# A change to a kernel

A Trainium2 kernel in raw Bass. Each change is traced through the code before it is run; then its result is given, and at the end why.

## The inputs

From the reference program:

~~~python
D_MODEL = 1024
BATCH = 1
SEQ = 256
DEPTH = 2
N_MIXERS = 4
F32 = jnp.float32
ROPE_THETA = 10000.0
DEEPNORM_ALPHA = (2.0 * DEPTH) ** 0.25
DEEPNORM_BETA = (8.0 * DEPTH) ** -0.25
LN_EPS = 1e-5
NEG_INF = -1e30
D_FF = ((8 * D_MODEL + 3 * 256 - 1) // (3 * 256)) * 256
RWKV_HEAD_DIM = 64
RWKV_HEADS = D_MODEL // RWKV_HEAD_DIM
RWKV_LORA_DECAY = 64
RWKV_LORA_ICLR = 64
RWKV_LORA_GATE = 128
RWKV_GN_EPS = 64e-5
GDN_HEAD_DIM = 128
GDN_HEADS = D_MODEL // GDN_HEAD_DIM
GDN_CONV = 4
GDN_CHUNK = 64
GDN_QKV = 3 * GDN_HEADS * GDN_HEAD_DIM
GDN_PROJ = 4 * GDN_HEADS * GDN_HEAD_DIM + 2 * GDN_HEADS
DIFF_HEADS = 8
DIFF_HEAD_DIM = D_MODEL // (2 * DIFF_HEADS)
ATTN_Q_BLOCK = 128
SWA_HEAD_DIM = 64
SWA_Q_HEADS = D_MODEL // SWA_HEAD_DIM
SWA_KV_HEADS = SWA_Q_HEADS // 8
SWA_WINDOW = 128
SWA_QKV = (SWA_Q_HEADS + 2 * SWA_KV_HEADS) * SWA_HEAD_DIM
N_META = 16
BLOCK = 128
SSD_HEADS = 8
SSD_HEAD_DIM = 64
SSD_D = SSD_HEADS * SSD_HEAD_DIM
SSD_GROUPS = 2
SSD_STATE = 64
def setup_inputs(seed=0):
    out = dict(first_inputs(seed))
    for name, value in second_inputs(seed + 1).items():
        if name != "x":
            out[name + "_2"] = value
    return out
def setup_inputs(seed=0):
    import zlib
    import numpy as np
    out = dict(_drawn_inputs(seed))
    spreads = {}
    factors = {'rwkv_w1': 8.0,
     'rwkv_w2': 8.0,
     'rwkv_a0': 5.752,
     'rwkv_k_k': 4.178,
     'rwkv_gn_g': 8.0,
     'rwkv_gn_b': 8.0,
     'gdn_norm_g': 8.0,
     'conv_b_2': 6.205,
     'd_skip_2': 8.0,
     'ssd_norm_g_2': 7.804,
     'fox_f_b_2': 27.984,
     'mla_q_norm_g_2': 8.0,
     'mla_kv_norm_g_2': 8.0}
    for name, (base, spread) in spreads.items():
        noise = np.random.default_rng([zlib.crc32(name.encode()), seed]).standard_normal(out[name].shape)
        drawn = base * np.exp(spread * noise) if base else spread * noise
        out[name] = jnp.asarray(drawn.astype(out[name].dtype))
    for name, factor in factors.items():
        out[name] = (out[name] * factor).astype(out[name].dtype)
    return out
~~~

## The kernel

This version passes the check below. Parts that the changes do not touch are left out, as marked.

~~~python
from contextlib import ExitStack
import numpy as np
import concourse.bass as bass
from concourse import mybir
ALU = mybir.AluOpType
ACT = mybir.ActivationFunctionType
F32 = mybir.dt.float32
F32R = mybir.dt.float32r
AX_X = mybir.AxisListType.X
P = 128
D = 1024
DT = D // P
SEQ = 256
META = 16
TALL = META + SEQ
DEPTH = 2
ALPHA = (2.0 * DEPTH) ** 0.25
# ... lines 18 to 23 stand in the diff
EPS_LN = 1e-5
NEG = -1e30
DECAY_SCALE = float(np.exp(-0.5))
BANKS = 8
PIECES = [(0, 1), (0, 0)] + [(0, q) for q in range(2, 6)] + [(1, q) for q in range(6)]
FIRST = 2
PROJECTION_PIECES = 3
PIECE_SLABS = 4
ADA_SLABS = len(PIECES) * PIECE_SLABS
PROJ_SLABS = 14
def _dense(name, layer, n_tiles, k_tiles):
    return [(name, layer, n, k) for n in range(n_tiles) for k in range(k_tiles)]
def _first_four(tiles, k_tiles):
    return [(*tile, k) for k in range(k_tiles) for tile in tiles]
def ffn_first(gate, up, layer, up0):
    return [(gate, layer, 0), (up, layer, up0), (gate, layer, 1), (up, layer, up0 + 1)]
def manifest():
    m = []
    def whole_slab():
        while len(m) % BLOCKS:
            m.append(("pad", 0, 0, 0))
    m += _dense("rwkv_k", 0, 8, 8)
    m += _dense("w1a1", 0, 1, 8)
    m += _dense("w2a2", 0, 8, 1)
    m += _dense("rwkv_r", 0, 8, 8)
    m += _dense("rwkv_v", 0, 8, 8)
    m += _dense("g1", 0, 1, 8)
    m += _dense("g2", 0, 8, 1)
    m += _dense("rwkv_out", 0, 8, 8)
    whole_slab()
    m += _first_four(ffn_first("ffn_in", "ffn_in", 0, FT), 8)
    for n in range(2, FT):
        m += [("ffn_in", 0, n, k) for k in range(8)] + [("ffn_in", 0, FT + n, k) for k in range(8)]
    m += _dense("ffn_out", 0, 8, FT)
    m += _first_four([("gdn_in", 0, n) for n in range(4)], 8)
    m += [("gdn_ba", 0, 0, 0)]
    m += _dense("gdn_in", 0, 32, 8)[32:]
    whole_slab()
    m += _dense("gdn_out", 0, 8, 8)
    whole_slab()
    m += _first_four(ffn_first("ffn_in", "ffn_in", 1, FT), 8)
    for n in range(2, FT):
        m += [("ffn_in", 1, n, k) for k in range(8)] + [("ffn_in", 1, FT + n, k) for k in range(8)]
    m += _dense("ffn_out", 1, 8, FT)
    for i in range(DEPTH):
        for f in (1, 2):
            whole_slab()
            m += _first_four(ffn_first(f"gate{f}", f"up{f}", i, 0), 8)
            for n in range(2, FT):
                m += [(f"gate{f}", i, n, k) for k in range(8)] + [(f"up{f}", i, n, k) for k in range(8)]
            m += _dense(f"down{f}", i, 8, FT)
            if f == 1:
                m += _first_four([("mix_in", i, n) for n in range(4)], 8)
                m += [("dtf", i, 0, 0)]
                m += _dense("mix_in", i, 19, 8)[32:]
                m += _dense("kr", i, 2, 8)
                whole_slab()
                m += _dense("uq", i, 4, 2)
                m += _dense("ukv", i, 4, 1)
                m += _dense("mix_out", i, 8, 8)
    return m
SPLIT = ("gdn_ba", "gdn_in", "dtf", "mix_in", "kr", "ffn_in", "ffn_out", "gate1", "up1", "down1", "gate2", "up2", "down2")
def split_slabs(m):
    return [s for s in range(-(-len(m) // BLOCKS)) if m[s * BLOCKS][0] in SPLIT]
STAGES = ("ffn", "gdn", "ffn", "ffn", "mixer", "ffn", "ffn", "mixer", "ffn")
STAGE_SLABS = {"ffn": FT * 24 // BLOCKS, "gdn": -(-(1 + 32 * 8) // BLOCKS), "mixer": -(-(1 + 21 * 8) // BLOCKS)}
STAGE_AT = [sum(STAGE_SLABS[x] for x in STAGES[:n]) for n in range(len(STAGES) + 1)]
HIGH_SLOT = {"ffn": 5, "gdn": 7, "mixer": 8}
def low_by_vector_engine(q):
    n = max(i for i in range(len(STAGES)) if STAGE_AT[i] <= q)
    return STAGES[n] == "ffn" and HIGHS <= q - STAGE_AT[n] < HIGHS + FT
def param_columns():
    cols, at = {}, 0
    def add(name, n):
        nonlocal at
        cols[name] = at
        at += n
    for i in range(DEPTH):
        add(f"ada_b{i}", 48)
        for s in range(2):
# ... lines 104 to 189 left out
def first_and_second_block(nc, stream, ada, params, consts, xin, cin, meta, out):
    M = manifest()
    HL = split_slabs(M)
    assert len(HL) == STAGE_AT[-1]
# ... lines 194 to 196 left out
    with ExitStack() as ctx:
# ... lines 198 to 202 left out
        high_at = ring_at + 4 * RING * BLOCKS * P
        arena_at = high_at + 4 * HIGHS * BLOCKS * P
# ... lines 205 to 208 left out
        ring = over("ring", [P, RING, BLOCKS, P], F32, ring_at)
        ring_low = over("ring_low", [P, RING, BLOCKS, P], F32R, ring_at)
        high = over("high", [P, HIGHS, BLOCKS, P], F32R, high_at)
        ada_ring = over("ada_ring", [P, HIGHS, 2, D], F32, high_at)
# ... lines 213 to 215 left out
        hidden_parts = {n: over(f"hidden_{n}", [P, FT, TALL], F32R, arena_at + slot_ * DT * tile_bytes)
                        for n, slot_ in (("high", 2), ("low", 6))}
# ... lines 218 to 238 left out
        slab_loaded = [sem(f"slab_loaded{s}") for s in range(RING)]
        slab_used = sem("slab_used")
        inputs_loaded, cond_loaded, consts_loaded = sem("inputs_loaded"), sem("cond_loaded"), sem("consts_loaded")
        ada_loaded = [sem(f"ada_loaded{n}") for n in range(HIGHS)]
# ... lines 243 to 246 left out
        low_by_gpsimd, low_by_vector = sem("weights_low_by_gpsimd"), sem("weights_low_by_vector")
# ... lines 248 to 310 left out
        def hidden_high(f, T):
            return hidden_parts["high"][:, f, 0:T]
# ... lines 313 to 362 left out
        def tokens_of(tau, cc):
            return slice(P * tau + 64 * cc, P * tau + 64 * cc + 64)
        def half_rows(h):
            return slice(64 * h, 64 * h + 64)
        def xview(T):
            return TALL - T
        norm_of = {"mixer": 0, "ffn": 1}
        block = ctx.enter_context(nc.Block())
        @block.sync
        def _(sp):
            slabs = -(-len(M) // BLOCKS)
            def ada_slab(a):
                if a >= HIGHS:
                    sp.wait_ge(ada_used, a - HIGHS + 1)
                sp.dma_start(ada_ring[:, a % HIGHS], ada[a]).then_inc(ada_loaded[a % HIGHS], 16)
            def slab(s):
                if s >= RING:
                    sp.wait_ge(slab_used, s - RING + 1)
                sp.dma_start(ring[:, s % RING], stream[s]).then_inc(slab_loaded[s % RING], 16)
            sp.dma_start(cond[:, :], cin).then_inc(cond_loaded, 16)
            for a in range(HIGHS):
                ada_slab(a)
            for dst, src in ((par[:, :], params), (arena[:, XAS, :, META:TALL], xin), (arena[:, US, :, 0:META], meta)):
                sp.dma_start(dst, src).then_inc(inputs_loaded, 16)
            for a in range(HIGHS, FIRST * PIECE_SLABS):
                ada_slab(a)
            slab(0)
            sp.dma_start(con[:, 0:CC["_late"]], consts[:, 0:CC["_late"]]).then_inc(consts_loaded, 16)
            sp.dma_start(masks, consts[:, CC["_n"]:CC["_all"]]).then_inc(masks_loaded, 16)
            for s in range(1, RING):
                slab(s)
            for s in range(RING, PROJ_SLABS + RING):
                slab(s)
                if s - RING < PROJECTION_PIECES * PIECE_SLABS:
                    ada_slab(FIRST * PIECE_SLABS + s - RING)
            for a in range((FIRST + PROJECTION_PIECES) * PIECE_SLABS, ADA_SLABS):
                ada_slab(a)
            sp.wait_ge(scratch_done, 1)
            sp.dma_start(late, consts[:, CC["_late"]:CC["_n"]]).then_inc(late_loaded, 16)
            for s in range(PROJ_SLABS + RING, slabs):
                slab(s)
            for half in range(2):
                js = slice(4 * half, 4 * half + 4)
                sp.wait_ge(output_ready, 4 * half + 4)
                sp.dma_start(out[:, js], arena[:, US, js, META:TALL]).then_inc(stored, 16)
            sp.wait_ge(stored, 32)
        @block.tensor
        def _(eng):
            pe = Counts()
            prev = [None] * BANKS
            at, owed, given_back = [0], [], [0]
            def freed(b):
                r = prev[b] or "vector"
                n = pe.nth(free[r][b], 1 if prev[b] else 0)
                prev[b] = None
                return free[r][b], n
            def mm(o, l, r, start=True, stop_=True, hold=False):
                ins = nc.tensor.matmul(o, l, r, start=start, stop=stop_, skip_group_check=True)
                if owed and not hold:
                    ins.then_inc(owed.pop(0), 1)
                return ins
            def transpose_to(o, x, rows=P, hold=False):
                ins = nc.tensor.transpose(o, x, con[0:rows, CC["ident"]:CC["ident"] + rows])
                if owed and not hold:
                    ins.then_inc(owed.pop(0), 1)
                return ins
            def closing(b, reader):
                prev[b] = reader
                return full[reader][b]
            def told(b, reader):
                return full[reader][b]
            def left(s):
                owed.extend([slab_used] * (s - given_back[0]))
                given_back[0] = s
            def w(key):
                while M[at[0]][0] == "pad":
                    at[0] += 1
                n = at[0]
                assert M[n] == key, (M[n], key)
                s = n // BLOCKS
                if n % BLOCKS == 0:
                    eng.wait_ge(slab_loaded[s % RING], 16 * (s // RING + 1))
                    left(s)
                at[0] += 1
                return ring[:, s % RING, n % BLOCKS, :]
            def split_block(key):
                while M[at[0]][0] == "pad":
                    at[0] += 1
                n = at[0]
# ... lines 452 to 463 stand in the diff
            def by_parts(o, w_high, w_low, x_high, x_low, first, last, signal=None):
                mm(o, w_high, x_high, first, False)
                mm(o, w_low, x_high, False, False)
                m = mm(o, w_high, x_low, False, last, hold=last and signal is not None)
                if last and signal is not None:
                    m.then_inc(signal, 1)
            def split_product(o, key, x_high, x_low, first, last, signal=None):
                w_high, w_low = split_block(key)
                by_parts(o, w_high, w_low, x_high, x_low, first, last, signal)
            def first_four(stage, tiles, T, signals):
                for b in range(4):
                    eng.wait_ge(*freed(b))
                for k in range(DT):
                    eng.wait_ge(input_high_ready, pe.nth(input_high_ready))
                    blocks = [split_block((*tile, k)) for tile in tiles]
                    x_high, x_low = input_high(stage, k, T), input_rest(k, T)
                    for b, (w_high, w_low) in enumerate(blocks):
                        mm(bank[b][:, 0:T], w_high, x_high, k == 0, False)
                        mm(bank[b][:, 0:T], w_low, x_high, False, False)
                    eng.wait_ge(input_low, pe.nth(input_low))
                    for b, (w_high, w_low) in enumerate(blocks):
                        m = mm(bank[b][:, 0:T], w_high, x_low, False, k == DT - 1, hold=k == DT - 1)
                        if k == DT - 1:
                            m.then_inc(signals[b], 1)
            def project_by_parts(stage, name, layer, n_tiles, T, banks, reader, n0=0, freed_by=None):
                for n in range(n_tiles):
                    b = banks[n % len(banks)]
                    eng.wait_ge(*freed(b))
                    for k in range(DT):
                        split_product(bank[b][:, 0:T], (name, layer, n0 + n, k), input_high(stage, k, T),
                                      input_rest(k, T), k == 0, k == DT - 1, closing(b, reader))
                    prev[b] = freed_by or reader
            def project(name, layer, n_tiles, k_tiles, rhs, T, banks, reader, n0=0, ready=None, final=False, freed_by=None):
                for n in range(n_tiles):
                    b = banks[n % len(banks)]
                    eng.wait_ge(*freed(b))
                    for k in range(k_tiles):
                        if n == 0 and ready is not None:
                            eng.wait_ge(ready, pe.nth(ready))
                        m = mm(bank[b][:, 0:T], w((name, layer, n0 + n, k)), rhs(k), k == 0,
                               k == k_tiles - 1, hold=k == k_tiles - 1)
                        if k == k_tiles - 1:
                            m.then_inc(closing(b, reader), 1)
                    prev[b] = freed_by or reader
                if final:
                    prev[b] = None
            resid = {"base": 0, "got": 0}
            def residual(n):
                while resid["got"] < n:
                    eng.wait_ge(resid_ready, pe.nth(resid_ready))
                    resid["got"] += 1
            def shift(T):
                for b in (1, 2, 3):
                    eng.wait_ge(*freed(b))
                mm(bank[3][:, 0:T], cm("half_mean"), x_sums(0, T), True, True, hold=True).then_inc(told(3, "vector"), 1)
            def early_mean(T):
                residual(7)
                eng.wait_ge(*freed(4))
                mm(bank[4][:, 0:T], cm("mean"), x_sums(0, T), True, False)
                mm(bank[4][:, 0:T], cm("mean"), x_sums(1, T), False, False)
            def out_projection(name, layer, k_tiles, rhs, T, n0=0, in_pairs=None):
                resid["got"] = 0
                for n in range(DT):
                    b = 6 + n % 2
                    eng.wait_ge(*freed(b))
                    residual(n - 1)
                    if n == 5:
                        shift(T)
                    for k in range(k_tiles):
                        if n == 7 and k == 5:
                            early_mean(T)
                        if n == 0 and k % 2 == 0 and in_pairs is not None:
                            eng.wait_ge(in_pairs, pe.nth(in_pairs))
                        m = mm(bank[b][:, 0:T], w((name, layer, n, k)), rhs(k), k == 0, k == k_tiles - 1,
                               hold=k == k_tiles - 1)
                        if k == k_tiles - 1:
                            m.then_inc(full["vector"][b], 1)
            def norm(T):
                t0 = xview(T)
                eng.wait_ge(*freed(5))
# ... lines 544 to 549 left out
            def ffn(name_g, name_u, name_d, layer, T, up0):
# ... lines 551 to 588 left out
                left(at[0] // BLOCKS)
# ... lines 590 to 613 left out
            def stream_slab(a):
# ... lines 615 to 617 left out
                eng.wait_ge(ada_loaded[a % HIGHS], 16 * (a // HIGHS + 1))
                if q == 0:
                    eng.wait_ge(*freed(6))
                for k in range(2):
                    for h in range(2):
                        o = 64 * k + 32 * h
                        m = mm(bank[6][o:o + 32, 0:512], CONDS[:, 2 * q + k], ada_ring[:, a % HIGHS, k, 512 * h:512 * h + 512],
# ... lines 625 to 653 left out
            for k in range(8):
                wk = ring[:, ((at[0] - 8 + k) // BLOCKS) % RING, (at[0] - 8 + k) % BLOCKS, :]
# ... lines 656 to 920 left out
            for k in range(8):
                c = slice(16 * k, 16 * k + 8)
                by_parts(bank[4][0:8, 0:SEQ], w_high[:, c], w_low[:, c], input_high("gdn", k, SEQ),
                         input_rest(k, SEQ), k == 0, k == 7, told(4, "scalar"))
            for k in range(8):
                c = slice(16 * k + 8, 16 * k + 16)
# ... lines 927 to 950 left out
            left(-(-at[0] // BLOCKS))
# ... lines 952 to 965 left out
            for p in range(2):
# ... lines 967 to 1032 left out
                for c in range(4):
                    tau, cc = c // 2, c % 2
                    rows, ts = half_rows(cc), slice(64 * c, 64 * c + 64)
# ... lines 1036 to 1079 left out
            def mixer(l):
# ... lines 1081 to 1084 left out
                for k in range(8):
                    c = slice(12 * k, 12 * k + 12)
# ... lines 1087 to 1100 left out
                left(-(-at[0] // BLOCKS))
# ... lines 1102 to 1243 left out
        def _(eng):
# ... lines 1245 to 1268 left out
            def weights_high(q):
                s = HL[q]
                eng.wait_ge(slab_loaded[s % RING], 16 * (s // RING + 1))
                if q >= HIGHS:
                    eng.wait_ge(slab_used, HL[q - HIGHS] + 1)
                act(high[:, q % HIGHS], ring[:, s % RING], ACT.Copy).then_inc(a.sig(high_ready), 1)
            def scaled(a_slab):
                at = a_slab % HIGHS
                eng.wait_ge(ada_loaded[at], 16 * (a_slab // HIGHS + 1))
# ... lines 1278 to 1451 left out
            for n in range(24):
# ... lines 1453 to 1462 left out
                if n % 2 == 0:
                    weights_high(STAGE_AT[1] + HIGHS + n // 2)
            na.preload_act_table_set("natural_log_exp_and_others")
            for c in range(4):
                t = slice(64 * c, 64 * c + 64)
# ... lines 1468 to 1479 left out
            for n in range(24, 32):
# ... lines 1481 to 1483 left out
                if n % 2 == 0 and HIGHS + n // 2 < STAGE_SLABS["gdn"]:
                    weights_high(STAGE_AT[1] + HIGHS + n // 2)
# ... lines 1486 to 1539 left out
            def mixer(l):
                weights_high(STAGE_AT[4 + 3 * l] + 2)
                eng.wait_ge(v2a, a.nth(v2a))
                for n in range(6):
# ... lines 1544 to 1551 left out
                    if n % 2 == 0:
                        weights_high(STAGE_AT[4 + 3 * l] + HIGHS + n // 2)
                for n in range(13):
# ... lines 1555 to 1559 left out
                    elif n < 6:
                        for e in range(2):
                            act(tl(7, 2 * (n - 4) + e, T), src, ACT.Copy, scale=cm("half_fox", 1, e)).then_inc(a.sig(free["scalar"][b] if e else astep), 1)
                    elif n < 10:
# ... lines 1564 to 1566 left out
                    if n % 2 == 0 and HIGHS + (n + 6) // 2 < STAGE_SLABS["mixer"]:
                        weights_high(STAGE_AT[4 + 3 * l] + HIGHS + (n + 6) // 2)
# ... lines 1569 to 1641 left out
        def _(eng):
# ... lines 1643 to 1736 left out
            def weights_low(q):
                eng.wait_ge(high_ready, q + 1)
                nv.tensor_tensor(ring_low[:, HL[q] % RING], ring[:, HL[q] % RING], high[:, q % HIGHS].bitcast(F32),
                                 ALU.subtract).then_inc(low_by_vector, 1)
            def ffn(n, T):
                q0 = STAGE_AT[n]
                weights_low(q0 + HIGHS)
                for f in range(FT):
# ... lines 1745 to 1757 left out
                    if f < FT - 1:
                        weights_low(q0 + HIGHS + 1 + f)
            def modulation(n, b):
                i, q = PIECES[n]
                at = slice(8 * q, 8 * q + 8)
# ... lines 1763 to 1778 left out
            for n in range(FIRST):
                for k in range(DT):
                    a = PIECE_SLABS * n + k // 2
                    w_k = ada_ring[:, a % HIGHS, k % 2]
                    if k % 2 == 0:
                        eng.wait_ge(ada_loaded[a % HIGHS], 16 * (a // HIGHS + 1))
# ... lines 1785 to 2036 left out
            def decay_rows():
# ... lines 2038 to 2041 left out
                for c in range(4):
                    cs = slice(64 * c, 64 * c + 64)
# ... lines 2044 to 2211 left out
                            nv.tensor_scalar(EE[0:sn, h, PK[i]:PK[i] + T - s0], bank[b][0:sn, s0:T], decay_col(i, h, sn), 0.0,
                                             ALU.add, ALU.min).then_inc(v.sig(sloped if i == 2 else vstep), 1)
                def weighted(j):
                    eng.wait_ge(decays_ready, v.nth(decays_ready))
                    x = EE[:, 2 * j:2 * j + 2]
                    nv.tensor_tensor(x, x, CB[:, j // 2].unsqueeze(1).to_broadcast([P, 2, 432]), ALU.mult).then_inc(v.sig(decayed), 1)
                def masked(h):
                    if h >= 4:
                        eng.wait_ge(probs_turned, 8 * l + h - 3)
                    for i, (q0, qn) in enumerate(QT):
                        kn, b = q0 + qn, 2 * (h % 2) + i // 2
                        if i != 1:
                            eng.wait_ge(full_for_vector[b], v.nth(full_for_vector[b]))
                        nv.tensor_tensor_reduce(out=prob(h)[0:qn, i, 0:kn], in0=bank[b][0:qn, (0, P, 0)[i]:(0, P, 0)[i] + kn],
                                                in1=cm("hidden_keys", kn, HIDDEN[i], qn), scale=-1.0, scalar=3e38, op0=ALU.add,
                                                op1=ALU.min, accum_out=least(h, i, qn)).then_inc(v.sig(logits_masked), 1)
                def finish(h):
                    eng.wait_ge(a2v, v.nth(a2v, 3))
                    sums = cols[:, 16 + 4 * (h % 4):19 + 4 * (h % 4)]
                    nv.reciprocal(sums, sums).then_inc(v.sig(vstep), 1)
                    eng.wait_ge(*v.last)
                    for i, (q0, qn) in enumerate(QT):
                        x = prob(h)[0:qn, i, 0:q0 + qn]
                        nv.tensor_scalar(x, x, total(h, i, qn), None, ALU.mult).then_inc(v.sig(probs_ready if i == 2 else vstep), 1)
                nv.memset(EE[:, :, 416:432], 0.0).then_inc(v.sig(vstep), 1)
                eng.wait_ge(*v.last)
                slopes(0)
                slopes(1)
                weighted(0)
                masked(0)
                masked(1)
                slopes(2)
                weighted(1)
                ssd_out(l, 0)
                slopes(3)
                weighted(2)
                ssd_out(l, 1)
                masked(2)
                weighted(3)
                masked(3)
                ssd_out(l, 2)
                ssd_out(l, 3)
                finish(0)
                finish(1)
                for g in range(2):
                    eng.wait_ge(full_for_vector[6 + g], v.nth(full_for_vector[6 + g]))
                    nv.tensor_scalar(small[:, g, 0:T], bank[6 + g][:, 0:T], 1.0 / 256, EPS_LN, ALU.mult, ALU.add).then_inc(v.sig(free["vector"][6 + g]), 1)
                nv.memset(cols[:, 59:60], 0.0).then_inc(v.sig(v2a), 1)
                for h in range(2, 6):
                    finish(h)
                    masked(h + 2)
                finish(6)
                finish(7)
                eng.wait_ge(a2v, v.nth(a2v))
                for j in range(4):
                    nv.scalar_tensor_tensor(out=tl(US, j, T), in0=tl(US, j, T), scalar=pc(f"ssd_g{l}", j),
                                                 in1=small[:, j // 2, 0:T], op0=ALU.mult, op1=ALU.mult).then_inc(v.sig(v2p if j == 3 else vstep), 1)
            def ssd_out(l, j):
                b = 6 + j % 2
                eng.wait_ge(full_for_vector[b], v.nth(full_for_vector[b]))
                nv.scalar_tensor_tensor(out=tl(US, j, T), in0=tl(2, j, T), scalar=pc(f"dskip{l}", j), in1=bank[b][:, 0:T],
                                             op0=ALU.mult, op1=ALU.add).then_inc(v.sig(free["vector"][b]), 1)
                eng.wait_ge(*v.last)
                nv.tensor_tensor(tl(US, j, T), tl(US, j, T), tl(3, j, T), ALU.mult).then_inc(v.sig(v2a if j == 3 else vstep), 1)
            for l in range(DEPTH):
                ffn(3 + 3 * l, T)
                residual(T, scale=0.5)
                norm(4 + 3 * l, T)
                mixer(l)
                Tm = after_mixer(l)
                residual(Tm)
                norm(5 + 3 * l, Tm)
                ffn(5 + 3 * l, Tm)
                residual(Tm, scale=0.5)
                norm(6 + 3 * l, Tm)
        @block.gpsimd
        def _(eng):
            g = Counts()
            g.sent[ada_used] = FIRST * PIECE_SLABS
            def rest(out, whole, part, signal):
# ... lines 2292 to 2298 stand in the diff
                for half, js in ((0, (1, 2, 3)), (1, (5, 6))):
                    s_ = x_sums(half, T)
                    for j in js:
                        if j > 4 * half + 1:
                            eng.wait_ge(*g.last)
                        first = tl(XAS, 4 * half, T, t0) if j == 4 * half + 1 else s_
                        ng.tensor_tensor(s_, first, tl(XAS, j, T, t0), ALU.add).then_inc(g.sig(sums_ready if j == 6 else pool_step), 1)
            def stage(n, T, To):
                q0 = STAGE_AT[n]
                weights_low(q0)
                weights_low(q0 + 1)
                eng.wait_ge(input_low, g.nth(input_low, DT))
                weights_low(q0 + 2)
                base_sums(To)
                if STAGES[n] == "ffn":
                    for f in range(FT):
                        eng.wait_ge(hidden_ready, g.nth(hidden_ready))
                        rest(hidden_rest(f, T), tl(6 + f // DT, f % DT, T), hidden_high(f, T).bitcast(F32), hidden_low)
                for q in range(q0 + HIGHS, STAGE_AT[n + 1]):
                    if not low_by_vector_engine(q):
                        weights_low(q)
            eng.wait_ge(ada_used, FIRST * PIECE_SLABS)
            for n in range(FIRST, FIRST + PROJECTION_PIECES):
                for k in range(DT):
                    a = PIECE_SLABS * n + k // 2
                    w_k = ada_ring[:, a % HIGHS, k % 2]
                    eng.wait_ge(ada_scaled, g.nth(ada_scaled))
                    if k:
                        if k > 1:
                            eng.wait_ge(*g.last)
                        ng.tensor_tensor(acc[:, n % 2], acc[:, n % 2], w_k, ALU.add).then_inc(g.sig(ada_used if k % 2 else pool_step), 1)
                eng.wait_ge(*g.last)
                ng.tensor_copy(acc[:, n % 2, 0:1], acc[:, n % 2, 0:1]).then_inc(later_piece, 1)
            eng.wait_ge(piece_summed, len(PIECES))
            base_sums(SEQ)
            for n in range(len(STAGES)):
                if n == 3:
                    eng.wait_ge(a2g, 1)
                    rest(input_parts["low"][:, :, 0:META], arena[:, US, :, 0:META],
                         input_parts["ffn"][:, :, 0:META].bitcast(F32), meta_low)
                stage(n, stage_tokens(n), stage_tokens(min(n + 1, len(STAGES) - 1)) if STAGES[n] == "mixer" else stage_tokens(n))
def _pack_stream(x):
    def padded(a, rows=P, width=P):
        full = np.zeros((rows, width), np.float32)
        full[: a.shape[0], : a.shape[1]] = a
        return full
    rk = x["rwkv_w_rkv"][0]
    gin = x["gdn_w_in"][0]
    dense = {
        ("rwkv_r", 0): rk[0], ("rwkv_k", 0): rk[1], ("rwkv_v", 0): rk[2],
        ("w1a1", 0): np.concatenate([x["rwkv_w1"][0], x["rwkv_a1"][0]], 1),
        ("w2a2", 0): np.concatenate([x["rwkv_w2"][0], x["rwkv_a2"][0]], 0),
        ("g1", 0): x["rwkv_g1"][0], ("g2", 0): x["rwkv_g2"][0], ("rwkv_out", 0): x["rwkv_w_out"][0],
        ("gdn_in", 0): gin[:, : 4 * D], ("gdn_out", 0): x["gdn_w_out"][0],
        ("gdn_ba", 0): np.concatenate([gin[P * k:P * k + P, 4 * D:] for k in range(8)], 1),
    }
    for i in range(DEPTH):
        dense["ffn_in", i], dense["ffn_out", i] = x["ffn_w_in"][i], x["ffn_w_out"][i]
        for f in (1, 2):
            dense[f"gate{f}", i] = x[f"ffn{f}_w_gate_2"][i]
            dense[f"up{f}", i] = x[f"ffn{f}_w_up_2"][i]
            dense[f"down{f}", i] = x[f"ffn{f}_w_down_2"][i]
        wi = x["w_in_2"][i]
        z, xbc, dt_, fq, fk, fv, f_, cq, ckv, kr = np.split(wi, np.cumsum([512, 768, 8, 256, 256, 256, 4, 256, 128]), 1)
        dense["mix_in", i] = np.concatenate([xbc, z, fq, fk, fv, cq, ckv], 1)
        dtf = np.concatenate([dt_, f_], 1)
        dense["dtf", i] = padded(np.concatenate([dtf[P * k:P * k + P] for k in range(8)], 1))
        swapped = np.concatenate([kr[:, 16:], kr[:, :16]], 1)
        dense["kr", i] = np.concatenate([np.tile(kr, (1, 4)), np.tile(swapped, (1, 4))], 1)
        uq = x["mla_w_uq_2"][i].reshape(256, 4, 96)
        rope = uq[:, :, 64:]
        dense["uq", i] = np.concatenate(
            [uq[:, :, :64].reshape(256, 256), rope.reshape(256, P),
             np.concatenate([rope[:, :, 16:], rope[:, :, :16]], 2).reshape(256, P)], 1)
        ukv = x["mla_w_ukv_2"][i].reshape(P, 4, 128)
        dense["ukv", i] = np.concatenate([ukv[:, :, :64].reshape(P, 256), ukv[:, :, 64:].reshape(P, 256)], 1)
        dense["mix_out", i] = x["w_out_2"][i]
    m = manifest()
    out = np.zeros((-(-len(m) // BLOCKS), P, BLOCKS, P), np.float32)
    for at, (name, layer, n, k) in enumerate(m):
        if name == "pad":
            continue
        out[at // BLOCKS, :, at % BLOCKS] = dense[name, layer][P * k:P * k + P, P * n:P * n + P]
# ... lines 2382 to 2443 left out
~~~

## The check

Each version is built for the chip and then run in the instruction-level simulator with its race detector on. The run must end, and the outputs must be finite and agree with the reference within bounds. A version can fail by a data race, a semaphore race, a deadlock, NaN or inf, wrong values, a read of memory that it has not written, or a refusal by the build. The simulator fills memory that was never written with NaN and refuses most reads of bytes that still belong to an earlier tile. The race detector takes semaphore waits and drains, with what follows from them, as order. Queue order serves between TensorE's matmuls and transposes, except in the row-tile case below; on another engine it does not order a compute instruction's write after an earlier compute instruction's read, whatever the distance. It also counts as data races, when nothing orders them, two engines on one PSUM bank and 32-partition quadrant, reads included; two matmuls from different row tiles of one tiling mode into one bank and quadrant; and two Pool instructions in which different Q7 cores both read or both write the same 16 partitions, the cores being counted from each operand's start partition. A wait on an engine's compute instruction covers its earlier compute instructions. Most reads of SBUF or PSUM bytes last written under another tensor's name are refused, padding included.

## Change 1, to the kernel above

~~~diff
--- before.py
+++ after.py
@@ -18,6 +18,7 @@
 FF = 2816
 FT = FF // P
 BLOCKS = 16
+QUARTER = BLOCKS // 4
 RING = 5
 HIGHS = 3
 SLOTS = 10
@@ -452,12 +453,13 @@
                 assert M[n] == key, (M[n], key)
                 s = n // BLOCKS
                 q = HL.index(s)
+                by_vector = sum(low_by_vector_engine(x) for x in range(q + 1))
+                if low_by_vector_engine(q):
+                    if n % BLOCKS == 0:
+                        eng.wait_ge(low_by_vector, by_vector)
+                elif n % QUARTER == 0:
+                    eng.wait_ge(low_by_gpsimd, 4 * (q - by_vector) + n % BLOCKS // QUARTER + 1)
                 if n % BLOCKS == 0:
-                    by_vector = sum(low_by_vector_engine(x) for x in range(q + 1))
-                    if low_by_vector_engine(q):
-                        eng.wait_ge(low_by_vector, by_vector)
-                    else:
-                        eng.wait_ge(low_by_gpsimd, q + 1 - by_vector)
                     left(s)
                 at[0] += 1
                 return high[:, q % HIGHS, n % BLOCKS, :], ring_low[:, s % RING, n % BLOCKS, :]
@@ -2292,7 +2294,10 @@
                 ng.tensor_tensor(out, whole, part, ALU.subtract).then_inc(signal, 1)
             def weights_low(q):
                 eng.wait_ge(high_ready, q + 1)
-                rest(ring_low[:, HL[q] % RING], ring[:, HL[q] % RING], high[:, q % HIGHS].bitcast(F32), low_by_gpsimd)
+                for part in range(4):
+                    of = slice(QUARTER * part, QUARTER * part + QUARTER)
+                    rest(ring_low[:, HL[q] % RING, of], ring[:, HL[q] % RING, of], high[:, q % HIGHS, of].bitcast(F32),
+                         low_by_gpsimd)
             def base_sums(T):
                 t0 = xview(T)
                 eng.wait_ge(base_ready, g.nth(base_ready))
~~~

### Trace

1. The diff, hunk by hunk.
 - Constants: `QUARTER = BLOCKS // 4`, which is 4.
 - `split_block` on the tensor engine: a vector-made slab is still awaited at its first block. A Pool-made slab is awaited at every fourth block, on `low_by_gpsimd`, with a count in quarters. `left(s)` stays at block 0.
 - `weights_low` on gpsimd: one subtraction over 16 blocks becomes four over 4 blocks each. They touch `ring_low`, `ring`, `high` and `low_by_gpsimd`, which rises by 4 a slab.

2. Are the new Pool operands legal, and do they cover the slab? `of` takes 0:4, 4:8, 8:12 and 12:16, so together they are the old range. Each `ring_low[:, slot, of]` is [128, 4, 128] in SBUF, with dim 0 over all partitions. The dtypes and the `bitcast(F32)` are as before. The quarters write disjoint bytes, and each Q7 core keeps its own 16 partitions, so two successive quarters share nothing across cores. `eng.wait_ge(high_ready, q + 1)` stands before all four. ACT raises `high_ready` only after waiting on `slab_loaded`, so both reads are ordered after their writers. This closes.

3. Is the count right? For a Pool slab, `by_vector` counts vector slabs up to q and excludes q itself. `q - by_vector` is therefore the number of earlier Pool slabs.
 - In stage 0, q = 0 and blocks 0, 4, 8, 12 wait for 1, 2, 3, 4.
 - At q = 2 they wait for 9 to 12.
 - Vector slabs run from q = 3 to 24 (`HIGHS <= q - STAGE_AT[n] < HIGHS + FT`, FT = 22). At q = 25, `by_vector` is 22 and three slabs precede, so the wait is for 13 to 16.

 Pool issues the same slabs in increasing q, four increments each. Every increment comes from one engine, so the count has one meaning. Total: six ffn stages of 11, plus 17, plus 2 × 11, is 105 slabs and a final value of 420. The arithmetic closes.

4. Can a block be read in a quarter whose first block was skipped? `split_block` advances one block at a time, except for the pad loop. `whole_slab()` ends pads at a multiple of 16, so the first block after them has n % 16 = 0. `first_four` takes 4 blocks per k, exactly one quarter. `gdn_ba` follows 32 blocks, so it opens a slab and its quarter 0 is awaited. Each block read has its own quarter awaited. This closes for reads of `w_low`.

5. Does handing a slab back still follow the end of Pool's work on it? The old wait at block 0 covered Pool's entire subtraction, whatever number of blocks was then used. The new waits cover only quarters that contain a used block. For a full slab, block 12 brings the wait for quarter 3, and `left(s)` comes at the next slab, so all four are covered. An ffn stage has 22 × 24 = 528 blocks, 33 whole slabs, so it closes there. A partly filled last slab remains to be tested.

6. Slab numbers for gdn. The rwkv part has 64 + 8 + 8 + 64 + 64 + 8 + 8 + 64 = 288 blocks, slabs 0 to 17. Stage 0 takes slabs 18 to 50, q = 0 to 32. The gdn part has 32 + 1 + 224 = 257 blocks, so 17 slabs: 51 to 67, q = 33 to 49. The last, slab 67, holds one real block and 15 pads. `whole_slab()` after it starts `gdn_out` at slab 68.

7. What is awaited for slab 67? At q = 49, `by_vector` is 22, so 27 Pool slabs precede (11 + 16). The block at n % 16 = 0 waits `low_by_gpsimd >= 4 * 27 + 0 + 1 = 109`. No `split_block` call falls at blocks 4, 8 or 12 of this slab, since those are pads. Increments 110, 111 and 112 have no waiter here. Pool's quarters 1, 2 and 3 of slab 67 may still be running, each reading `ring` and `high` and writing `ring_low` in ring slot 67 % 5 = 2.

8. When is slot 2 reused? After the gdn projections stands `left(-(-at[0] // BLOCKS))`. It rounds up, so slab 67 is handed back and `slab_used` rises to 68 on a following matmul. SP has `sp.wait_ge(slab_used, s - RING + 1)`: slab 72 needs 68, and 72 % 5 = 2. The DMA `ring[:, s % RING]` writes the whole slot, including the bytes that quarters 1 to 3 read and write through `ring_low`.

9. Does another chain order Pool's late quarters before that DMA? SP waits only on `slab_used` there, and a wait on increment 109 covers earlier Pool instructions, not later ones. After slab 67's quarters, Pool's next work is `stage(2)`, beginning with `weights_low(q0)`. That waits for `high_ready` of q = 50, which is slab 72 itself, so any later Pool signal follows slab 72's load and cannot precede it. `base_sums` and the `input_low` wait come before the loop over remaining q. The lines before the handback are partly left out, but they would need a wait for 112 to help, and the printed `split_block` is the rewritten waiter. No order exists. On the same ground ACT's `weights_high(52)` waits `HL[49] + 1 = 68` and may overwrite `high[:, 49 % 3]` while quarters 1 to 3 read it.

10. The mixer's end is the same kind. 32 + 1 + 120 + 16 = 169 blocks, 11 slabs, the last with 9 blocks. Block 8 brings the wait for quarter 2, so quarter 3 is unawaited when the rounded-up `left` hands the slab back. This fault is met later, in each mixer.

11. Could the remaining pieces deadlock? No new wait asks more of Pool than the old one at block 0 did, and Pool's four quarters follow one another with no wait between, so no cycle is added. Values are unchanged when the quarters land in time, since the late quarters concern pads.

12. Weighing: the counts and operands hold. The single-block last gdn slab leaves three Pool instructions outside every wait before its ring slot and high slot are released. This is a missing order rather than a matter of timing, and the race detector counts unordered accesses to the same SBUF bytes. The forecast is a data race between Pool's subtraction on slab 67 and the DMA of slab 72 (or ACT's write of the high slot), with the mixer's tail as a later instance.

Verdict before the run: it fails with a data race (chance of passing: 5 in 100).

### Result

The version failed with a data race.

~~~text
RaceCondition: Single-core race (core 0)
WRITE(ring_49) without proper synchronization with prior op WRITE(ring_low_50) which is Pool instruction #176, but this WRITE is only synchronized with Pool instructions through #175. The current op is SDMA packets on HWDGE queue of SP (qSPDynamicHW) engines 0,1,2,3,4,5,6,7,8,9,10,11,12,13,14,15 (#127 on engine 0).
Prior Instruction I-23893 :  PL TensorTensor out=[dt.float32r@ring_low_50_set+4608:[[10240, 128], [1, 512]]] in=[dt.float32@ring_49_set+4608:[[10240, 128], [1, 512]], dt.float32@high_51_set+2560:[[6144, 128], [1, 512]]] op=AluOpType.subtract  update:S[weights_low_by_gpsimd]++1
Current Instruction I-301 :  SP DMACopy wait:S[slab_used]>=68 out=[dt.float32@ring_49_set+4096:[[10240, 128], [1, 2048]]] in=[dt.float32@stream_set+18874368:[[2048, 128], [1, 2048]]] queue=qSPDynamicHW mode=Copy oob_is_err=True cce_op=AluOpType.bypass single_packet=False ant_dge_precooked=True  update:S[slab_loaded2]+=16
~~~

## Trying a fix

Steps 7 to 9 found it: `slab_used`>=68 admits slab 72 (stream offset 18874368) into slot 2 at 4096, while Pool #176, quarter 1 at 4608, is unawaited; #175 is increment 109. `left` must await the handed-back slab's last quarter, which also serves step 10's mixers.

~~~diff
--- before.py
+++ after.py
@@ -434,4 +434,8 @@
                 return full[reader][b]
             def left(s):
+                if s > given_back[0] and s - 1 in HL:
+                    q = HL.index(s - 1)
+                    if not low_by_vector_engine(q):
+                        eng.wait_ge(low_by_gpsimd, 4 * (q + 1 - sum(low_by_vector_engine(x) for x in range(q + 1))))
                 owed.extend([slab_used] * (s - given_back[0]))
                 given_back[0] = s
~~~

For slab 67 the added count is 4 * (50 - 22) = 112, awaited before the matmul that raises `slab_used` to 68, so both SP and ACT follow all four quarters. Mixer tails get the same order. Full slabs repeat a count already reached. Pool's later quarters need no further wait, so no cycle appears. The remaining risk is a left-out user of `low_by_gpsimd` that still counts whole slabs. Chance of passing: 92 in 100.

The patched version passed the check.

The run confirms that awaiting the last quarter at the handback removes the race; the patched version was not run on a chip. It cures the fault and keeps the quarter waits. It gives up the overlap of the matmuls after a handback with Pool's work on the unread quarters. The mixer tails pass through the same `left`, though no run tested them alone. The wait could also stand before each rounded-up `left` call.

## Why change 1 failed

The writers that refill a slab's slots must be ordered after every Pool instruction on it, also those whose blocks nobody reads; here the printed writers, SP and ACT, wait only on the release, so the release must follow them all. Before the change, `q + 1 - by_vector` at block 0 covered Pool's one subtraction over the whole slab, so even a rounded-up `left` followed it.

A chip could be harmed: the overview page of the Trainium skill calls unsynced concurrent access to the same memory a real hazard. No chip run shows it.

The trace in hindsight. Steps 6 to 9 decided it, and they hold. Recounted: 288 blocks before the first split stage, 528 an ffn stage, 257 in gdn, 169 a mixer, 27 Pool slabs before q = 49, 105 in all, 420 increments.

Step 9 rested on left-out lines for the absence of another wait; the message's "only synchronized with Pool instructions through #175" settles that. ACT's `weights_high(52)` overwriting `high` slot 1 (not reported by the run) would likely follow from the same missing wait, though the lines that place that call are left out. The mixer's unawaited quarter 3 (step 10, not reached by the failing run) follows from the printed code, unless a line left out before that handback awaits it. The patched version has neither, since its `left` awaits all quarters of any Pool-made slab before handing it back.

To carry over. When one producer instruction per buffer slot is split into parts with a wait per part, check partly filled slots: the next write of the slot must be ordered after every part, including those whose data nobody reads. Where the writer waits only on the release, the release must follow every part.
